# A change to a kernel

A Trainium2 kernel in raw Bass. Each change is traced through the code before it is run; then its result is given, and at the end why.

## The inputs

From the reference program:

~~~python
D_MODEL = 1024
BATCH = 1
SEQ = 1024
DEPTH = 1
DEC_BATCH = 1
DEC_SEQ = 32
PAST_LEN = 128
CHUNK = 64
HEAD_DIM = 64
D_CONV = D_MODEL // 2
CONV_W = 3
SWA_HEADS = 8
SWA_KV = 2
WINDOW = 128
DSA_HEADS = 8
DSA_KV = 2
TOPK_MAX = 256
IDX_HEADS = 4
IDX_DIM = 64
QBLK = 128
D_FF = 2816
FFN_CONV_W = 3
EPS = 1e-6
NEG = -1e30
SCALE = HEAD_DIM ** -0.5
IDX_SCALE = IDX_DIM ** -0.5
SPLIT_SIZES = [D_CONV, D_CONV, D_CONV,
               SWA_HEADS * HEAD_DIM, SWA_KV * HEAD_DIM, SWA_KV * HEAD_DIM,
               DSA_HEADS * HEAD_DIM, DSA_KV * HEAD_DIM, DSA_KV * HEAD_DIM,
               IDX_HEADS * IDX_DIM, IDX_DIM, IDX_HEADS,
               D_MODEL, D_MODEL, D_MODEL]
SPLIT_POINTS = [int(v) for v in np.cumsum(SPLIT_SIZES)[:-1]]
P_IN = int(sum(SPLIT_SIZES))
kernel_name = 'hybrid_streaming_encoder_step'
_drawn_inputs = setup_inputs
def setup_inputs(seed: int = 0) -> dict:
    key = jax.random.key(seed)
    ks = jax.random.split(key, 24)
    def nrm(k, shape, scale):
        return jax.random.normal(k, shape, jnp.float32) * scale
    swa_cache = min(WINDOW, PAST_LEN)
    return {
        'x_prompt': nrm(ks[0], (BATCH, SEQ, D_MODEL), 1.0),
        'x_sample': nrm(ks[1], (DEC_BATCH, DEC_SEQ, D_MODEL), 1.0),
        'state_conv_a': nrm(ks[2], (DEPTH, DEC_BATCH, CONV_W - 1, D_CONV), 0.5),
        'cache_swa_k': nrm(ks[3], (DEPTH, DEC_BATCH, swa_cache, SWA_KV, HEAD_DIM), 1.0),
        'cache_swa_v': nrm(ks[4], (DEPTH, DEC_BATCH, swa_cache, SWA_KV, HEAD_DIM), 1.0),
        'cache_dsa_k': nrm(ks[5], (DEPTH, DEC_BATCH, PAST_LEN, DSA_KV, HEAD_DIM), 1.0),
        'cache_dsa_v': nrm(ks[6], (DEPTH, DEC_BATCH, PAST_LEN, DSA_KV, HEAD_DIM), 1.0),
        'cache_idx_k': nrm(ks[7], (DEPTH, DEC_BATCH, PAST_LEN, IDX_DIM), 1.0),
        'state_ffn_conv': nrm(ks[8], (DEPTH, DEC_BATCH, FFN_CONV_W - 1, D_FF), 1.0),
        'norm_mix': 1.0 + nrm(ks[9], (DEPTH, D_MODEL), 0.1),
        'w_in': nrm(ks[10], (DEPTH, D_MODEL, P_IN), D_MODEL ** -0.5),
        'conv_a': nrm(ks[11], (DEPTH, CONV_W, D_CONV), 0.5),
        'w_a_out': nrm(ks[12], (DEPTH, D_CONV, D_MODEL), D_CONV ** -0.5),
        'attn_sinks': nrm(ks[13], (DEPTH, SWA_HEADS), 0.5),
        'w_swa_o': nrm(ks[14], (DEPTH, SWA_HEADS * HEAD_DIM, D_MODEL), (SWA_HEADS * HEAD_DIM) ** -0.5),
        'w_dsa_o': nrm(ks[15], (DEPTH, DSA_HEADS * HEAD_DIM, D_MODEL), (DSA_HEADS * HEAD_DIM) ** -0.5),
        'w_out': nrm(ks[16], (DEPTH, D_MODEL, D_MODEL), D_MODEL ** -0.5),
        'norm_ffn': 1.0 + nrm(ks[17], (DEPTH, D_MODEL), 0.1),
        'w_gate': nrm(ks[18], (DEPTH, D_MODEL, D_FF), D_MODEL ** -0.5),
        'w_up': nrm(ks[19], (DEPTH, D_MODEL, D_FF), D_MODEL ** -0.5),
        'conv_ffn': nrm(ks[20], (DEPTH, FFN_CONV_W, D_FF), 0.5),
        'w_down': nrm(ks[21], (DEPTH, D_FF, D_MODEL), D_FF ** -0.5),
        'norm_final': 1.0 + nrm(ks[22], (D_MODEL,), 0.1),
    }
def setup_inputs(seed=0):
    import zlib
    import numpy as np
    out = dict(_drawn_inputs(seed))
    spreads = {}
    factors = {'attn_sinks': 45.146}
    for name, (base, spread) in spreads.items():
        noise = np.random.default_rng([zlib.crc32(name.encode()), seed]).standard_normal(out[name].shape)
        drawn = base * np.exp(spread * noise) if base else spread * noise
        out[name] = __import__('jax').numpy.asarray(drawn.astype(out[name].dtype))
    for name, factor in factors.items():
        out[name] = (out[name] * factor).astype(out[name].dtype)
    return out
~~~

## The kernel

This version passes the check below. Parts that the changes do not touch are left out, as marked.

~~~python
from contextlib import ExitStack, contextmanager
import concourse.bass as bass
from concourse import mybir
ALU = mybir.AluOpType
ACT = mybir.ActivationFunctionType
F32 = mybir.dt.float32
F32R = mybir.dt.float32r
BF16 = mybir.dt.bfloat16
P = 128
D = 1024
KT = D // P
SEQ, DEC = 1024, 32
# ... lines 13 to 51 left out
Q_A11, Q_A12, Q_S2, Q_S1, Q_S3, Q_S4, Q_A22 = range(7)
NQ = 7
KH = KT // 2
HALF = TOK // 2
QP = HALF // 2
HALVED = (1, 3)
PAIRS = KT // 2
KD = 3
DOWN_ORDER = (Q_A11, Q_S1, Q_S2, Q_S4, Q_S3, Q_A12, Q_A22)
LATE_ROWS, EARLY_ROWS = range(HALF // P + 1, SEQ // P + 1), range(HALF // P + 1)
# ... lines 62 to 143 left out
    def wait(self, mark=None):
# ... lines 145 to 153 left out
def build(nc, ins, outs):
    with ExitStack() as ctx:
# ... lines 156 to 271 left out
        for q, (slot, part) in {Q_A11: (0, 0), Q_A12: (0, 1), Q_S3: (1, 0), Q_A22: (1, 1)}.items():
# ... lines 273 to 284 left out
        def keep(name, cols, rows=P):
# ... lines 286 to 310 left out
        PS = ctx.enter_context(nc.psum_tensor("ps", [P, 8, BANK], F32))
# ... lines 312 to 356 left out
        pair_sum, pair_hi, pair_lo, pair_done, added = (
            sem(n) for n in ("pair_sum", "pair_hi", "pair_lo", "pair_done", "added"))
# ... lines 359 to 390 left out
        def group(k, rows=P):
# ... lines 392 to 415 left out
        def pair_count(m, q):
            return NQ * m + DOWN_ORDER.index(q) + 1
# ... lines 418 to 422 left out
        def pair_source(m, q):
            if q in DSUM:
                return DSUM[q][:, :]
            return pair_quarter(m, *{Q_A11: (0, 0), Q_A12: (0, 1), Q_A22: (1, 1)}[q])
        def pair_banks(m, q):
            p = m % PAIRS
            x, y, z = (0, 1, 0, 3)[p], (3, 3, 3, 1)[p], 2
            return {Q_A12: y, Q_S1: z, Q_S4: z}.get(q, x)
        def pair_to(m, q):
            late = q in (Q_S2, Q_S1, Q_S3, Q_S4)
            tile = 2 * (m % PAIRS) + (q in (Q_S1, Q_S3, Q_A22))
            return X2[:, tile, HALF if late else 0:TOK if late else HALF]
# ... lines 435 to 441 left out
        Y_BY = {5: "act", 6: "dve", 7: "act", 8: "dve", 0: "act", 1: "dve", 2: "act", 3: "dve", 4: "act"}
        Y_ORDER = list(Y_BY)
        assert sorted(Y_ORDER) == sorted((*LATE_ROWS, *EARLY_ROWS)) and set(Y_ORDER[:len(LATE_ROWS)]) == set(LATE_ROWS)
        def y_banks(i):
            first = (0, 2, 6)[Y_ORDER.index(i) % 3]
            return PS[0:rows_of(i), first:first + 2, :].rearrange("p b n -> p (b n)")
        def y_count(i):
            return Y_BY[i], sum(Y_BY[a] == Y_BY[i] for a in Y_ORDER[:Y_ORDER.index(i) + 1])
# ... lines 450 to 538 left out
        def _(sp):
# ... lines 540 to 650 left out
            def load_quarters(f, half):
                if f == 1:
                    sp.wait_ge(lo_ready, J_FFN + half)
                else:
                    sp.wait_ge(sums_ready, sums_before(f))
                    sp.wait_ge(q_lo_ready, products_before(f - 1) + Q_A12 + 1 if half == 0 else products_before(f))
# ... lines 657 to 670 left out
            def load_halved(g, t):
                f, last = first_of(g) + t, PAIRS * HALVED.index(g) - 1
                if t < KD and last > 0:
                    sp.wait_ge(pair_done, pair_count(last, Q_S3))
                elif last > 0:
                    sp.wait_ge(pair_done, pair_count(last, Q_A12))
# ... lines 677 to 681 left out
            def load_pair(m):
                g, p = HALVED[m // PAIRS], m % PAIRS
                if m > 1:
                    sp.wait_ge(pair_sum, len(SUMS) * (m - 1))
                    sp.wait_ge(pair_lo, pair_count(m - 2, Q_A22))
# ... lines 687 to 699 left out
            for f in range(1, FT):
# ... lines 701 to 703 left out
                else:
                    sp.wait_ge(sums_ready, sums_before(FT))
                    sp.wait_ge(q_lo_ready, products_before(FT - 1) + Q_A12 + 1)
# ... lines 707 to 734 left out
            for j in range(2):
                sp.wait_ge(pair_sum, len(SUMS) * 3)
                sp.wait_ge(pair_lo, pair_count(2, Q_A22))
# ... lines 738 to 750 left out
            for i in Y_ORDER:
# ... lines 752 to 757 left out
        def _(pool):
# ... lines 759 to 927 left out
            def pair_sums(m):
# ... lines 929 to 934 left out
                else:
                    pool.wait_ge(pair_lo, pair_count(m - 1, Q_S1))
                nc.gpsimd.tensor_tensor(DSUM[Q_S1][:, :], a21, a22, ALU.add).then_inc(pair_sum, 1)
                if m > 0:
                    pool.wait_ge(pair_lo, pair_count(m - 1, Q_S2))
                pool.wait_ge(pair_sum, sum_count(m, Q_S1))
                nc.gpsimd.tensor_tensor(DSUM[Q_S2][:, :], DSUM[Q_S1][:, :], a11, ALU.subtract).then_inc(pair_sum, 1)
                if m > 0:
                    pool.wait_ge(pair_lo, pair_count(m - 1, Q_S4))
# ... lines 944 to 947 left out
                else:
                    pool.wait_ge(pair_done, pair_count(m - 1, Q_S3))
# ... lines 950 to 980 left out
            for n, rows in enumerate((LATE_ROWS, EARLY_ROWS)):
# ... lines 982 to 988 left out
        def _(pe):
# ... lines 990 to 1121 left out
            late, sparse = late_gates(), sparse_gates()
            def fill(units):
                for _ in range(units):
                    next(late)
# ... lines 1126 to 1237 left out
            def attend_sparse(ps):
# ... lines 1239 to 1241 left out
                for y, pair in enumerate(ps):
                    late = y + 2 < len(ps) and ps[y + 2]["ahead"] == 1
                    if y + 2 < len(ps) and not late:
# ... lines 1245 to 1252 left out
                    if late:
# ... lines 1254 to 1313 left out
            for f in range(1, FT):
# ... lines 1315 to 1325 left out
                product(f, Q_A12, Y_PAIR, True, G_HI, G_LO, tile=KH)
# ... lines 1327 to 1341 left out
            def down_jobs(g):
                nf = DOWN_GROUPS[g]
                for j in range(KT):
                    n, k = J_DOWN[g] + j, j % 2
                    if g == 2 and j == 2:
                        pe.wait_ge(f_out, 2 * (FT - 1) - 1)
                        pe.wait_ge(added, pair_count(PAIRS - 1, Q_A22))
# ... lines 1349 to 1351 left out
                    if g == 0 and j == 1:
                        pe.wait_ge(last_gate, FT - 1)
                    if g == 2 and j < 2:
                        pe.wait_ge(added, pair_count(PAIRS - 1, (Q_A12, Q_S4)[j]))
                    for t in range(nf):
                        if j == 0:
                            pe.wait_ge(f_lo, jobs_before(g) + t + 1)
                        for w, x in ((WHI, F_HI[t]), (WHI, F_LO[t]), (WLO, F_HI[t])):
                            for b in range(NB):
                                last = nc.tensor.matmul(
                                    PS[:, NB * k + b, 0:PIECE], w[:, k, t, :], x[:, b * PIECE:(b + 1) * PIECE],
                                    start=t == 0 and w is WHI and x is F_HI[t], stop=t == nf - 1 and w is WLO)
                    last.then_inc(job_done, 1)
            def pair_product(m, q, hi, lo, first=False, ready=None, between=None):
                s, p, pair = m // PAIRS, m % PAIRS, pair_banks(m, q)
                pe.wait_ge(pair_lo, pair_count(m, q))
                for t in range(KD):
                    if p == 0 and ready is not None:
                        pe.wait_ge(*ready(s, t))
                    for w, x in ((DQ_HI[q], hi), (DQ_HI[q], lo), (DQ_LO[q], hi)):
                        for b in range(2):
                            last = nc.tensor.matmul(
                                PS[:, 2 * pair + b, 0:QP], w[:, t * P:(t + 1) * P], x(t, b * QP, (b + 1) * QP),
                                start=first and t == 0 and w is DQ_HI[q] and x is hi,
                                stop=t == KD - 1 and w is DQ_LO[q], skip_group_check=not first)
                    if t == 0 and between:
                        between()
                last.then_inc(pair_done, 1)
            def mixed(d):
                return (lambda t, a, e: E_HI[d][t][:, a:e]), (lambda t, a, e: E_LO[d][t][:, a:e])
            def second(at):
                return (lambda t, a, e: B2_HI[:, t, at + a:at + e]), (lambda t, a, e: B2_LO[:, t, at + a:at + e])
            def down_pairs(s):
                for m in range(PAIRS * s, PAIRS * (s + 1)):
                    p, g = m % PAIRS, HALVED[s]
                    if p < 2:
                        pe.wait_ge(taken[p], evicted(J_DOWN[g - 1] + KT - 2 + p))
                    else:
                        pe.wait_ge(added, pair_count(m - 2, Q_A22) if p == 2 else pair_count(m - 1, Q_A12))
                    pair_product(m, Q_A11, *mixed(0), True, lambda s, t: (b_ready, whole_count(s, t, 0)))
                    if p == 0:
                        pe.wait_ge(taken[1], evicted(J_DOWN[g - 1] + KT - 1))
                    else:
                        pe.wait_ge(added, pair_count(m - 1, Q_S4))
                    pair_product(m, Q_S1, *mixed(1), True, lambda s, t: (d_ready[1], mixed_count(s, t)))
                    pe.wait_ge(added, pair_count(m, Q_A11))
                    pair_product(m, Q_S2, *mixed(2), False, lambda s, t: (d_ready[2], mixed_count(s, t)))
                    pe.wait_ge(added, pair_count(m, Q_S1))
                    pair_product(m, Q_S4, *second(HALF), False, lambda s, t: (b_ready, whole_count(s, t, 1)))
                    pe.wait_ge(added, pair_count(m, Q_S2))
                    pair_product(m, Q_S3, *mixed(3), False, lambda s, t: (d_ready[3], mixed_count(s, t)))
                    if p == 0 and s == 0:
                        pe.wait_ge(f_out, 2 * (FT - 1) - 1)
                    elif p == 0:
                        pe.wait_ge(state_out, 1)
                    else:
                        pe.wait_ge(added, pair_count(m - 2, Q_A22) if p == PAIRS - 1 else pair_count(m - 1, Q_A12))
                    pair_product(m, Q_A12, *second(0), True)
                    pe.wait_ge(added, pair_count(m, Q_S3))
                    pair_product(m, Q_A22, *mixed(4), False, lambda s, t: (d_ready[4], mixed_count(s, t)),
                                 late_sums if m == 2 * PAIRS - 1 else None)
            def late_sums():
                pe.wait_ge(ssq_sum, 2 * KT + 2)
                row_sums(SSQ, LATE_ROWS, 4).then_inc(y_sums, 1)
            def row_sums(squares, rows, bank, first=True, last=True):
                for i in rows:
                    sums = nc.tensor.matmul(PS[0:rows_of(i), bank, i:i + 1], squares[:, i * P:i * P + rows_of(i)],
                                            ONES[:, :], start=first and i == rows[0], stop=last, skip_group_check=True)
                return sums
            def y_rows(i):
                n, r = Y_ORDER.index(i), rows_of(i)
                first = (0, 2, 6)[n % 3]
                if n >= 3:
                    eng, count = y_count(Y_ORDER[n - 3])
                    pe.wait_ge(y_ready[eng], count)
                for j in range(KT):
                    transpose(PS[0:r, first + j // 4, (j % 4) * P:(j % 4 + 1) * P],
                              xg(j)[:, i * P:i * P + r], y_t if j == KT - 1 else None)
            down_jobs(0)
            down_pairs(0)
# ... lines 1432 to 1444 stand in the diff
        @block.scalar
        def _(act):
            def copy(out, in_):
                return nc.scalar.activation(out, in_, ACT.Copy)
            def split(n0, i, k, raw=RAW, tiles=KT):
                act.wait_ge(raw_full[k], 32 * (n0 // 2 + i + k))
                if not (isinstance(i, int) and n0 + 2 * i + k <= 2):
                    act.wait_ge(job_done, n0 + 2 * i + k - 2)
                copy(WHI[:, k, 0:tiles, :], raw[:, k, 0:tiles, :]).then_inc(hi_ready, 1)
            def split_half(q, part):
                k, n, tiles = q % 2, J_SG + q, slice(KT // 2 * part, KT // 2 * (part + 1))
                if part == 0:
                    act.wait_ge(raw_half[k], 16 * (q // 2))
                    act.wait_ge(half_done, q - 1)
                else:
                    act.wait_ge(raw_full[k], 32 * evicted(n))
                    act.wait_ge(job_done, n - 2)
                copy(WHI[:, k, tiles, :], WIN[:, k, tiles, :]).then_inc(hi_half if part == 0 else hi_ready, 1)
            def following(n0, i, k, raw=RAW, tiles=KT):
                split(n0, i, 1, raw, tiles) if k == 0 else split(n0, i + 1, 0, raw, tiles)
            def done(n0, i, k):
                act.wait_ge(job_done, n0 + 2 * i + k)
            def h_high(i):
                r = rows_of(i)
                act.wait_ge(h_t, i + 1)
                src = PS[:, 2 * (i % 3):2 * (i % 3) + 2, :].rearrange("p b (j t) -> p (b j) t", t=P)
                copy(H_HI[:, :, i * P:i * P + r], src[:, :, 0:r]).then_inc(h_hi, 1)
            for i in range(NT + 1):
                r = rows_of(i)
                act.wait_ge(x_in[i], 16)
                if i >= 1:
                    act.wait_ge(x_sq, i)
                else:
                    act.wait_ge(ss_clear, 1)
                nc.scalar.activation(XJ[0:r, :], XIN[0:r, i, :], ACT.Square,
                                     accum_out=ss[0:r, 0, i:i + 1]).then_inc(x_sq, 1)
                if i >= 5:
                    h_high(i - 5)
            for i in range(NT - 4, NT + 1):
                h_high(i)
            act.wait_ge(tables_t, 1)
            copy(VEC[:, 0:VEC_ROWS], PS[:, 6, 0:VEC_ROWS])
            copy(VEC[:, VEC_ROWS:VEC_ROWS + S_ROWS], PS[:, 6, P:P + S_ROWS]).then_inc(tables_ready, 1)
            split(0, 0, 1)
            for n in range(1, J_A):
                i, k = n // 2, n % 2
                following(J_IDX, i, k)
                done(J_IDX, i, k)
                if n < 3:
                    for p0 in (0, HD):
                        rows = slice(p0, p0 + HD)
                        last = nc.scalar.mul(tokens(QI[rows, 2 * (n - 1) + p0 // HD, :]),
                                             PS[rows, NB * k:NB * k + NB, 0:PIECE], SCALE)
                    last.then_inc(idx_hi, 1)
                else:
                    nc.scalar.mul(tokens(WIT[:, :]), PS[HD:HD + IDXH, NB * k:NB * k + NB, 0:PIECE], IDXH ** -0.5)
                    copy(tokens(KI[0:HD, :]), group(k, HD))
                    copy(tokens(KI_HI[HD:P, :]), group(k, HD))
                    copy(tokens(KI_HI[0:HD, :]), group(k, HD)).then_inc(idx_hi, 1)
            def idx_relus(m):
                if m == 0:
                    act.wait_ge(rows_t, R_IDX_C + 1)
                    act.wait_ge(tables_ready, 1)
                    copy(KSI[:, 0:PAST], PS[:, 6, 0:PAST]).then_inc(rows_out, 1)
                    act.wait_ge(rows_t, R_IDX_W + 1)
                    w0 = IDXH * SEL[0]
                    copy(WI[:, w0:IDXH * (NT + 1)], PS[:, 7, w0:IDXH * (NT + 1)]).then_inc(rows_out, 1)
                for c, _ in idx_steps(m):
                    i = SCORED[c // IDXH]
                    n = (i + 1) * P if i < NT else PAST + DEC
                    act.wait_ge(idx_s, c + 1)
                    if c >= 2:
                        act.wait_ge(idx_sum, c - 1)
                    src = PS[:, 6:8, :].rearrange("p b n -> p (b n)")[:, 0:n]
                    nc.scalar.activation(S_SB[:, c % 2, 0:n], src, ACT.Relu).then_inc(idx_relu, 1)
                if m == 5:
                    for y, (a, b) in enumerate(TRIPLES):
                        act.wait_ge(rows_t, R_IDX_K + y + 1)
                        r = rows_of(a)
                        copy(KI_ROWS[0:r, a:b, :],
# ... lines 1525 to 1778 left out
            def quarter_high(f, q):
                src = {Q_A11: A11, Q_A12: A12, Q_S2: S2[:, :], Q_S1: S1[:, :], Q_S3: S3[:, :], Q_S4: S4[:, :],
                       Q_A22: A22}[q]
                if q in (Q_A11, Q_A12, Q_A22):
# ... lines 1783 to 1787 left out
                else:
                    act.wait_ge(job_done, J_FFN if q in (Q_A11, Q_A12) else J_FFN + 1)
# ... lines 1790 to 1816 left out
            def pair_high(m, *which):
                jobs = J_DOWN[HALVED[m // PAIRS] - 1]
                for q in which:
# ... lines 1820 to 1823 left out
                    if m % PAIRS == 0 and q in (Q_A11, Q_A12):
# ... lines 1825 to 1827 left out
                    elif m > 0:
                        act.wait_ge(pair_done, pair_count(m - 1, q))
                    copy(DQ_HI[q], pair_source(m, q)).then_inc(pair_hi, 1)
            def down_jobs(g):
                s = g // 2
                for j in range(KT):
                    n = J_DOWN[g] + j + 1
                    if j < KT - 1 and n > J_DOWN[0] + 1:
                        if n == J_DOWN[2] + 1:
                            act.wait_ge(pair_done, pair_count(PAIRS - 1, Q_A22))
# ... lines 1838 to 1856 left out
            quarter_high(1, Q_A12)
# ... lines 1858 to 1863 left out
            for f in range(1, FT):
# ... lines 1865 to 1879 left out
                if more:
                    quarter_high(f + 1, Q_A12)
# ... lines 1882 to 1889 left out
            act.wait_ge(product_done, products_before(FT - 1) + Q_A12 + 1)
# ... lines 1891 to 1897 left out
            for m in range(PAIRS):
# ... lines 1899 to 1905 left out
                if m == PAIRS - 1:
                    act.wait_ge(pair_done, pair_count(m, Q_A12))
# ... lines 1908 to 1911 left out
            def column(j, a=0, e=TOK):
                if j == KT - 2:
                    act.wait_ge(pair_lo, pair_count(2 * PAIRS - 1, Q_A22))
                nc.scalar.activation(xg(j)[:, a:e], X2[:, j, a:e], ACT.Copy, scale=vec_at(j, V_NF)).then_inc(y_columns, 1)
            for m in range(PAIRS, 2 * PAIRS):
                if m == PAIRS:
                    pair_high(m, *DOWN_ORDER[4:])
                for i, q in enumerate(DOWN_ORDER):
                    if m < 2 * PAIRS - 1:
                        pair_high(m + 1, q)
                    if m > PAIRS and i < 4:
                        j = 2 * (m - 1 - PAIRS) + i // 2
                        if i % 2 == 0:
                            act.wait_ge(added, pair_count(m - 1, Q_A22))
# ... lines 1926 to 1930 left out
            act.wait_ge(added, pair_count(last, Q_S4))
# ... lines 1932 to 1934 left out
            act.wait_ge(added, pair_count(last, Q_S3))
            nc.scalar.activation(SQ_LATE[:, :], X2[:, KT - 1, HALF:TOK], ACT.Square).then_inc(res_sq, 1)
            column(KT - 1, HALF, TOK)
            act.wait_ge(added, pair_count(last, Q_A12))
            square(KT - 2, SQ, 0, HALF)
            column(KT - 2, 0, HALF)
            act.wait_ge(added, pair_count(last, Q_A22))
            square(KT - 1, SQ_LAST, 0, HALF)
            for i in (i for i in Y_ORDER if Y_BY[i] == "act"):
                act.wait_ge(y_rstd, 1 if i in LATE_ROWS else 2)
                act.wait_ge(y_t, Y_ORDER.index(i) + 1)
# ... lines 1946 to 1948 left out
        def _(dve):
# ... lines 1950 to 2284 left out
            def attend(ps):
# ... lines 2286 to 2297 left out
                for y, pair in enumerate(ps):
# ... lines 2299 to 2302 left out
                    else:
                        early = after and after["ahead"] == 2
                        if early:
# ... lines 2306 to 2310 left out
                        for c in range(max(count, 4)):
# ... lines 2312 to 2315 left out
                            if c <= 1 and after and not early:
# ... lines 2317 to 2403 left out
            def quarter_low(f, *which):
                for q in which:
                    src = {Q_A11: A11, Q_A12: A12, Q_S2: S2[:, :], Q_S1: S1[:, :], Q_S3: S3[:, :], Q_S4: S4[:, :],
# ... lines 2407 to 2410 left out
            def gate_first(f):
                dve.wait_ge(product_done, products_before(f) + Q_A12 + 1)
# ... lines 2413 to 2451 left out
            def mixed_raw(s, j):
# ... lines 2453 to 2455 left out
                if s > 0:
                    dve.wait_ge(pair_done, pair_count(PAIRS * s - 1, Q_A22))
# ... lines 2458 to 2484 left out
            def pair_low(m, *which):
                for q in which:
                    dve.wait_ge(pair_hi, pair_count(m, q))
                    V_.tensor_tensor(DQ_LO[q], pair_source(m, q), DQ_HI[q].bitcast(F32),
                                     ALU.subtract).then_inc(pair_lo, 1)
            def add(m, q):
                dve.wait_ge(pair_done, pair_count(m, q))
                if q in (Q_A12, Q_S3, Q_S4):
                    dve.wait_ge(added, pair_count(m, {Q_A12: Q_A11, Q_S3: Q_S1, Q_S4: Q_S2}[q]))
                to = halves(pair_to(m, q))
                V_.tensor_tensor(to, bank_pair(pair_banks(m, q)), to, ALU.add).then_inc(added, 1)
# ... lines 2496 to 2498 left out
            def down_jobs(g):
                s = g // 2
                if g == 2:
                    dve.wait_ge(added, pair_count(PAIRS - 1, Q_A22))
# ... lines 2503 to 2538 left out
            def y_rows(i):
                r = rows_of(i)
                dve.wait_ge(y_rstd, 1 if i in LATE_ROWS else 2)
                dve.wait_ge(y_t, Y_ORDER.index(i) + 1)
                V_.tensor_scalar(Y[0:r, i, :], y_banks(i), ss[0:r, 2, i:i + 1], None,
                                 ALU.mult).then_inc(y_ready["dve"], 1)
# ... lines 2545 to 2560 left out
            quarter_low(1, Q_A11, Q_A12)
# ... lines 2562 to 2594 left out
            for j in range(KH):
                mix_low(j, 4)
            gate_first(1)
            up_last(1)
            quarter_low(2, Q_A11, Q_A12)
            gate_last(1)
            quarter_low(2, Q_S2, Q_S1, Q_S3)
            for f in range(2, FT):
                dve.wait_ge(conv_ready, f - 1)
                dve.wait_ge(f_stored, 32 * (f - 1))
                conv(f - 1)
                if f == 2:
                    quarter_low(f, Q_S4)
                quarter_low(f, Q_A22)
                more = f + 1 < FT
                if more:
                    quarter_low(f + 1, Q_A11)
                gate_first(f)
                if f == 2:
                    scale_silu(1)
                tile_out(f - 1)
                if more:
                    quarter_low(f + 1, Q_A12)
                if f < 5:
                    up_last(f)
                if more:
                    quarter_low(f + 1, Q_S2, Q_S1)
                if f > 4:
                    up_last(f)
                if more:
                    quarter_low(f + 1, Q_S3)
                else:
                    down_low(J_DOWN[0], DOWN_GROUPS[0])
                    tile_low(0, 0)
                gate_last(f)
                if more:
                    quarter_low(f + 1, Q_S4)
            for t in range(1, DOWN_GROUPS[0]):
                tile_low(0, t)
            down_low(J_DOWN[0] + 1, DOWN_GROUPS[0])
            dve.wait_ge(conv_ready, FT - 1)
            dve.wait_ge(f_stored, 32 * (FT - 1))
            conv(FT - 1)
            down_add(0, 0)
            down_low(J_DOWN[0] + 2, DOWN_GROUPS[0])
            tile_out(FT - 1)
            down_jobs(0)
            for k in range(2):
                dve.wait_ge(taken[k], evicted(J_DOWN[0] + KT - 2 + k))
            for m in range(PAIRS):
                for i, q in enumerate(DOWN_ORDER):
                    add(m, q)
                    following_lows(m, i)
                    if i in (2, 5) and 0 < m and 2 * (m - 1) + i // 5 < DOWN_GROUPS[2]:
                        tile_low(2, 2 * (m - 1) + i // 5)
                    if m == PAIRS - 1 and q == Q_A12:
                        down_low(J_DOWN[2], DOWN_GROUPS[2])
            down_jobs(2)
            for k in range(2):
                dve.wait_ge(taken[k], evicted(J_DOWN[2] + KT - 2 + k))
            dve.wait_ge(job_done, J_END - 1)
            last = 2 * PAIRS - 1
            for m in range(PAIRS, 2 * PAIRS):
                for i, q in enumerate(DOWN_ORDER):
                    if m == last and q == Q_A12:
                        square_sum(KT - 2, SQ[:, HALF:TOK], HALF, TOK)
                        square_sum(KT - 1, SQ_LATE[:, :], HALF, TOK)
                    if m == last and q == Q_A22:
                        dve.wait_ge(y_sums, 1)
                        variance(LATE_ROWS, 4)
                        square_sum(KT, SQ[:, 0:HALF], 0, HALF)
                        scales(LATE_ROWS, 1)
                    add(m, q)
                    following_lows(m, i)
                    if m == PAIRS and i == 5:
                        V_.memset(SSQ[:, :], 0.0).then_inc(ssq_sum, 1)
                        V_.memset(SQ_LAST[:, HALF:EARLY_ROWS[-1] * P + P], 0.0)
                    if m > PAIRS and i in (1, 2 if m == last else 3):
                        square_sum(2 * (m - 1 - PAIRS) + i // 2)
            dve.wait_ge(added, pair_count(last, Q_A22))
# ... lines 2675 to 2684 stand in the diff
_INS = ["x_prompt", "x_sample", "state_conv_a", "cache_swa_k", "cache_swa_v", "cache_dsa_k", "cache_dsa_v",
        "cache_idx_k", "state_ffn_conv", "norm_mix", "w_in", "conv_a", "w_a_out", "attn_sinks", "w_swa_o",
        "w_dsa_o", "w_out", "norm_ffn", "w_gate", "w_up", "conv_ffn", "w_down", "norm_final"]
_OUTS = [(1, SEQ, D), (1, DEC, D),
         (1, 1, 2, D_CONV), (1, 1, P, NKV, HD), (1, 1, P, NKV, HD), (1, 1, SEQ, NKV, HD), (1, 1, SEQ, NKV, HD),
         (1, 1, SEQ, HD), (1, 1, 2, D_FF),
         (1, 1, 2, D_CONV), (1, 1, P, NKV, HD), (1, 1, P, NKV, HD), (1, 1, DEC, NKV, HD), (1, 1, DEC, NKV, HD),
         (1, 1, DEC, HD), (1, 1, 2, D_FF)]
def kernel(**inputs):
    import numpy as _np
    import concourse.bacc as _bacc
    from concourse import mybir as _mybir
    from concourse.bass_utils import run_bass_kernel_spmd as _run
    nc = _bacc.Bacc("TRN2", target_bir_lowering=False, num_devices=1, dynamic_dma_scratch_size=4096)
    arrays, ins = {}, {}
    for name in _INS:
        a = _np.ascontiguousarray(inputs[name])
        arrays[f"in_{name}"] = a
        ins[name] = nc.dram_tensor(f"in_{name}", a.shape, _mybir.dt.from_np(a.dtype), kind="ExternalInput").ap()
    outs = [nc.dram_tensor(f"out_{i}", shape, _mybir.dt.float32, kind="ExternalOutput").ap()
            for i, shape in enumerate(_OUTS)]
    build(nc, ins, outs)
    r = _run(nc, [arrays], core_ids=[0])
    return tuple(r.results[0][f"out_{i}"] for i in range(len(_OUTS)))
~~~

## The check

Each version is built for the chip and then run in the instruction-level simulator with its race detector on. The run must end, and the outputs must be finite and agree with the reference within bounds. A version can fail by a data race, a semaphore race, a deadlock, NaN or inf, wrong values, a read of memory that it has not written, or a refusal by the build. The simulator fills memory that was never written with NaN and refuses most reads of bytes that still belong to an earlier tile. The race detector takes semaphore waits and drains, with what follows from them, as order. Queue order serves between TensorE's matmuls and transposes, except in the row-tile case below; on another engine it does not order a compute instruction's write after an earlier compute instruction's read, whatever the distance. It also counts as data races, when nothing orders them, two engines on one PSUM bank and 32-partition quadrant, reads included; two matmuls from different row tiles of one tiling mode into one bank and quadrant; and two Pool instructions in which different Q7 cores both read or both write the same 16 partitions, the cores being counted from each operand's start partition. A wait on an engine's compute instruction covers its earlier compute instructions. Most reads of SBUF or PSUM bytes last written under another tensor's name are refused, padding included.

## Change 1, to the kernel above

~~~diff
--- before.py
+++ after.py
@@ -1432,13 +1432,14 @@
             down_jobs(2)
             down_pairs(1)
             pe.wait_ge(y_columns, KT)
-            y_rows(Y_ORDER[0])
+            for i in Y_ORDER[:2]:
+                y_rows(i)
             pe.wait_ge(ssq_sum, 2 * KT + 3)
             row_sums(SSQ, EARLY_ROWS, 5, last=False)
             pe.wait_ge(res_sq, 2 * KT + 2)
             row_sums(SQ_LAST, EARLY_ROWS, 5, first=False).then_inc(y_sums, 1)
             pe.wait_ge(added, pair_count(2 * PAIRS - 1, Q_A22))
-            for i in Y_ORDER[1:]:
+            for i in Y_ORDER[2:]:
                 if i == EARLY_ROWS[0]:
                     pe.wait_ge(y_columns, KT + 2)
                 y_rows(i)
@@ -2675,10 +2676,10 @@
             dve.wait_ge(y_columns, KT + 1)
             V_.tensor_scalar(xg(KT - 1)[:, 0:HALF], X2[:, KT - 1, 0:HALF], vec_at(KT - 1, V_NF), None,
                              ALU.mult).then_inc(y_columns, 1)
+            late, early = ([i for i in rows if Y_BY[i] == "dve"] for rows in (Y_ORDER[:len(LATE_ROWS)], Y_ORDER[len(LATE_ROWS):]))
+            y_rows(late[0])
             dve.wait_ge(y_sums, 2)
             variance(EARLY_ROWS, 5)
-            late, early = ([i for i in rows if Y_BY[i] == "dve"] for rows in (Y_ORDER[:len(LATE_ROWS)], Y_ORDER[len(LATE_ROWS):]))
-            y_rows(late[0])
             scales(EARLY_ROWS, 2)
             for i in (*late[1:], *early):
                 y_rows(i)
~~~

### Trace

1. The hunks.
 - PE tail: `y_rows(Y_ORDER[0])` becomes a loop over `Y_ORDER[:2]`, so row tile 6 is transposed before the waits on `ssq_sum`, `res_sq` and `added`. This touches PSUM banks, `y_t` and `y_columns`.
 - PE tail, second loop: it now starts at `Y_ORDER[2:]`.
 - DVE tail: the `late, early` line and `y_rows(late[0])` move ahead of `dve.wait_ge(y_sums, 2)` and `variance(EARLY_ROWS, 5)`.

2. Numbers. TOK = 1056, HALF = 528, HALF//P = 4, so LATE_ROWS = 5..8 and EARLY_ROWS = 0..4. Y_ORDER = 5, 6, 7, 8, 0, 1, 2, 3, 4. `first = (0, 2, 6)[n % 3]` gives tile 5 banks 0-1, tile 6 banks 2-3 and tile 7 banks 6-7. The row sums use banks 4 and 5.

3. Last pair: m = 7, p = 3. `x, y, z` = 3, 1, 2, and a product uses banks 2·pair and 2·pair+1. So A11, S2, S3 and A22 use banks 6-7, S1 and S4 use 4-5, and A12 uses 2-3. On DVE, `add(7, Q_A12)` reads banks 2-3 through `bank_pair(pair_banks(m, q))`.

4. Does anything hold the PE write of tile 6 into banks 2-3 until that read ends? Inside `y_rows`, `if n >= 3` is false for n = 1, so it adds no wait. Before it stands `pe.wait_ge(y_columns, KT)`, threshold 8.

5. What does 8 imply? ACT's printed tail waits `added` S3, does `column(KT - 1, HALF, TOK)`, then waits `added` A12 and does `column(KT - 2, 0, HALF)`. DVE waits KT + 1 = 9 and adds the tenth, and tile 0 waits for KT + 2 = 10. Thus ACT's last column is count 9 and the late half of column 7 is count 8. That increment comes before ACT's A12 wait, so 8 proves the S3 add and not the A12 add.

6. Other PE waits in m = 7. A22's product waits `added` for S3, which precedes A12 in DOWN_ORDER. `late_sums` waits `ssq_sum` 2·KT + 2. DVE issues the two late `square_sum` calls before `add(m, q)` for A12, and the next one, `square_sum(KT, ...)`, is what the separate wait 2·KT + 3 names. So the smaller count does not cover the add.

7. Could `pair_lo` for (7, A22), awaited by the A22 product, cover it? `following_lows` is left out. The count in step 5 puts a late `column(KT - 2)` ahead of ACT's S3 wait, and `column` waits that same `pair_lo` for j = KT - 2. ACT's `SQ_LATE` square follows it, and DVE's `square_sum(KT - 1, SQ_LATE...)` consumes that square before the A12 add. A low made after the A12 add would have deadlocked the passing kernel, so it is made earlier and gives no cover.

8. In the old order, tile 6 followed `ssq_sum` 2·KT + 3, whose square on ACT comes after `added` A12, and also `added` A22. Both waits now come after the transposes of tile 6. PE write and DVE read meet on banks 2-3, all quadrants, unordered. The Trainium skill's PSUM page says two engines on one bank and quadrant must be separated by a semaphore, and that the hardware does not arbitrate. Matmul time between them is no order.

9. Tile 6's data: its tokens 768..895 lie in the late halves of the columns, complete at count 8. That side closes.

10. DVE hunk: `y_rows(6)` waits `y_rstd` 1 and `y_t` 2. PE now reaches the second `y_t` without needing anything later from DVE, since `y_columns` 8 comes from ACT. PE then gives `y_sums` 2 independently of this DVE output, so no cycle forms. It reads `ss[0:r, 2, 6:7]`, the late scale announced by `y_rstd` 1.

11. Tile 7 on banks 6-7 still follows `added` A22, so it is ordered after that add's read. Tile 8 reuses banks 0-1 behind `y_ready`. Neither is affected.

12. Weighing: one fault, tile 6's transposes into banks 2-3 against `add(7, Q_A12)`. No wait on any chain separates them, so the detector should report a PSUM data race, even though timing would probably leave the values right.

Verdict before the run: it fails with a data race (chance of passing: 6 in 100).

### Result

The version failed with a data race.

~~~text
PsumBankConflict: PSUM bank conflict (core 0): PE WRITE(ps) and the earlier DVE READ(ps) both use PSUM bank 2, partitions 0-31, and nothing orders them: the earlier instruction is DVE instruction #2005 and engine PE is only synchronized with DVE instructions through #2004.
Prior Instruction I-22139 : DVE TensorTensor wait:S[added]>=50 out=[dt.float32@residual_50_set+6336:[[8448, 128], [1, 528]]] in=[dt.float32@ps_set+1024:[[4096, 128], [512, 2], [1, 264]], dt.float32@residual_50_set+6336:[[8448, 128], [1, 528]]] op=AluOpType.add  update:S[added]++1
Current Instruction I-15017 :  PE Matmult out=[dt.float32@ps_set+1024:[[4096, 128], [1, 128]]] in=[dt.float32@ident_227_set:[[128, 128], [1, 128]], dt.float32@y_columns_163_set+768:[[4224, 128], [1, 128]]] start_tensor_calc=True stop_tensor_calc=True is_transpose=True tile_size=(128, 128) tile_position=(0, 0) 
~~~

## Trying a fix

Steps 3 to 8 found it: PE I-15017 is tile 6's first transpose (y_columns columns from 768, bank 2); DVE I-22139 is add(7, Q_A12), waiting added>=50. PE covers DVE only through #2004, not #2005. Tile 6 needs a wait for the A12 add, count 55.

~~~diff
--- before.py
+++ after.py
@@ -1433,6 +1433,7 @@
             down_pairs(1)
             pe.wait_ge(y_columns, KT)
-            for i in Y_ORDER[:2]:
-                y_rows(i)
+            y_rows(Y_ORDER[0])
+            pe.wait_ge(added, pair_count(2 * PAIRS - 1, Q_A12))
+            y_rows(Y_ORDER[1])
             pe.wait_ge(ssq_sum, 2 * KT + 3)
             row_sums(SSQ, EARLY_ROWS, 5, last=False)
~~~

Count 55 of added is signalled by the add that reads banks 2-3, so every transpose of tile 6 follows that read. The add needs only products PE issued earlier, and the later A22 increment comes after the counted ones, so neither a cycle nor a semaphore race appears. Tile 6 still precedes the waits on ssq_sum and res_sq. The remaining risk is the moved DVE read of ss beside variance(EARLY_ROWS, 5), whose body is left out; its columns are likely disjoint. Chance of passing: 92 in 100.

The patched version passed the check.

The run confirms that count 55 closes the race, without a deadlock; the patched version was not run on a chip. The patch cures the fault with exactly the needed order. It gives up only tile 6's overlap with the A12 add. One correction to "The add needs only products PE issued earlier": it also stands behind `square_sum(KT - 1, SQ_LATE[:, :], HALF, TOK)`, which ACT feeds. The forecast on `ss` rested on left-out lines.

## Why change 1 failed

The rule is on the Trainium skill's PSUM page: two engines on one bank and quadrant must be separated by a semaphore, because the hardware does not arbitrate. Before the change `pe.wait_ge(ssq_sum, 2 * KT + 3)` and the wait for the A22 add both stood ahead of tile 6. On a chip an overlap raises `PSUM_COLLISION` and can return wrong data, and an early transpose would overwrite the product. Whether the timing allows that was not run.

The trace in hindsight. Steps 3 to 6 decided it, and they hold. The message bears out the missing order, including step 6's finding that `ssq_sum` 2·KT + 2 stops short of the add. Step 7 rests on left-out lines (`following_lows`, the late `column(KT - 2)`) and argues from the passing kernel not deadlocking; the message agrees with it. Step 12's "timing would probably leave the values right" is a guess, not run. The patched version keeps the DVE hunk and passes, which agrees with steps 9 and 10 on tile 6's data and on the absence of a cycle; no run tested that hunk alone.

To carry over. When PE work into a PSUM bank pair is moved ahead of waits, find the last access to those banks, read or write, by each other engine, and check that a remaining wait covers that instruction, itself or through a later one of its engine, and not merely an earlier one.
